# A change to a kernel

A Trainium2 kernel in Tile. Each change is traced through the code before it is run; then its result is given, and at the end why.

## The inputs

From the reference program:

~~~python
D_MODEL = 1024
BATCH = 1
SEQ = 1024
DEPTH = 1
DEC_BATCH = 8
DEC_SEQ = 16
PAST_LEN = 256
CHUNK = 64
D_SSM = 512
SSM_GROUP = 16
N_SSM_GROUPS = D_SSM // SSM_GROUP
SSM_STATE = 64
D_POOL = 256
POOL_WINDOWS = (2, 4, 8, 16)
N_POOL_GROUPS = len(POOL_WINDOWS)
POOL_GROUP = D_POOL // N_POOL_GROUPS
POOL_BUF = max(POOL_WINDOWS) - 1
N_MEM = 256
MEM_HEADS = 4
D_MEM = 256
MEM_HEAD_DIM = D_MEM // MEM_HEADS
D_MIX = D_SSM + D_POOL + D_MEM
N_BRANCH = 3
D_FF = 2816
CONV_W = 3
EPS = 1e-6
DT_MIN = 1e-3
DT_MAX = 1e-1
kernel_name = "hybrid_streaming_encoder_step"
F32 = jnp.float32
~~~

The reference program's inputs, by name, type and shape:

~~~text
x_prompt: float32 [1, 1024, 1024]
x_sample: float32 [8, 16, 1024]
mem_prompt: float32 [1, 256, 1024]
cache_mem_k: float32 [1, 8, 256, 4, 64]
cache_mem_v: float32 [1, 8, 256, 4, 64]
state_ssm_re: float32 [1, 8, 32, 64]
state_ssm_im: float32 [1, 8, 32, 64]
state_pool: float32 [1, 8, 15, 256]
state_conv: float32 [1, 8, 2, 2816]
g_pre1: float32 [1, 1024]
w_in: float32 [1, 1024, 1024]
ssm_lam_re: float32 [1, 32, 64]
ssm_lam_im: float32 [1, 32, 64]
ssm_log_dt: float32 [1, 32]
ssm_b_re: float32 [1, 32, 64, 16]
ssm_b_im: float32 [1, 32, 64, 16]
ssm_c_re: float32 [1, 32, 16, 64]
ssm_c_im: float32 [1, 32, 16, 64]
ssm_d: float32 [1, 512]
w_glu: float32 [1, 512, 512]
b_glu: float32 [1, 512]
w_pool: float32 [1, 4, 64, 64]
pool_scale: float32 [1, 256]
g_mem: float32 [1, 1024]
w_mem_k: float32 [1, 1024, 256]
w_mem_v: float32 [1, 1024, 256]
w_gate: float32 [1, 1024, 3072]
b_gate: float32 [1, 3072]
w_br_ssm: float32 [1, 512, 1024]
w_br_pool: float32 [1, 256, 1024]
w_br_mem: float32 [1, 256, 1024]
w_out: float32 [1, 1024, 1024]
g_post1: float32 [1, 1024]
g_pre2: float32 [1, 1024]
w_ffn_up: float32 [1, 1024, 5632]
w_dw: float32 [1, 3, 2816]
b_dw: float32 [1, 2816]
w_ffn_down: float32 [1, 2816, 1024]
g_post2: float32 [1, 1024]
~~~

## The kernel

This version passes the check below. Parts that the changes do not touch are left out, as marked.

~~~python
from contextlib import ExitStack
import concourse.bass as bass
import concourse.tile as tile
from concourse import mybir
from concourse.masks import make_identity
F32 = mybir.dt.float32
F32R = mybir.dt.float32r
I32 = mybir.dt.int32
AF = mybir.ActivationFunctionType
OP = mybir.AluOpType
AX = mybir.AxisListType
PSUM = bass.MemoryType.PSUM
DRAM = bass.MemoryType.DRAM
NT = 1152
NFF = 22
EPS = 1e-6
NSG = 6
V_GPRE1, V_GPRE2, V_GMEM, V_BGATE, V_BGLU = 0, 8, 16, 24, 48
V_PSCALE, V_D, V_WDW, V_BDW, V_GPOST1, V_GPOST2, V_N = 52, 54, 58, 124, 146, 154, 162
C_INV, C_INVW, C_E16, C_N = 0, 32, 34, 50
LOG2E = 1.4426950408889634
LN2_HI, LN2_LO = 0.693145751953125, 1.42860682030941723212e-6
INV2PI = 0.15915494309189535
PI2_1, PI2_2, PI2_3 = 6.28125, 1.93500518798828125e-3, 3.0199159819567e-7
RMAGIC = 12582912.0
class K:
    def __init__(self, tc, ctx, I, O, dbg=None):
        self.tc, self.nc, self.ctx, self.I, self.O = tc, tc.nc, ctx, I, O
        self.dbg = dbg or {}
        self.const = ctx.enter_context(tc.tile_pool(name="const", bufs=1))
        self.mp = ctx.enter_context(tc.tile_pool(name="m", bufs=9))
        self.raw = ctx.enter_context(tc.tile_pool(name="raw", bufs=3))
        self.w1 = ctx.enter_context(tc.tile_pool(name="w1", bufs=6))
        self.dram = ctx.enter_context(tc.tile_pool(name="dram", bufs=1, space=DRAM))
        self.ps = ctx.enter_context(tc.tile_pool(name="ps", bufs=4, space=PSUM))
    def pc(self):
        return self.ps.tile([128, 512], F32, tag="c", name="pc")
    def sm(self):
        return self.ps.tile([128, 512], F32, tag="s", name="ps")
    def mtile(self, shape, dt=F32, name="mt"):
        return self.mp.tile(shape, dt, tag="m", name=name)
    def rawtile(self, shape, name="rawt"):
        return self.raw.tile(shape, F32, tag="raw", name=name)
    def dump(self, name, ap):
        if name in self.dbg:
            self.nc.sync.dma_start(self.dbg[name], ap)
    def split(self, hi, lo, src, eng=None):
        nc = self.nc
        nc.scalar.activation(hi, src, AF.Copy)
        (eng or nc.vector).tensor_sub(lo, src, hi)
    def load_raw(self, src, shape=(128, 8, 128)):
        r = self.rawtile(list(shape))
        self.nc.sync.dma_start(r, src)
        return r
    def load_w(self, src, shape=(128, 8, 128), pool=None, tag="w", dst=None, r=None):
        pool = pool or self.w1
        if r is None:
            r = self.load_raw(src, shape)
        if dst is None:
            dst = [pool.tile(list(shape), F32R, tag=tag, name=n) for n in ("whi", "wlo")]
        self.split(dst[0], dst[1], r)
        return dst
    def rsqrt(self, pool, ss, n):
        nc = self.nc
        v = pool.tile([128, n], F32, tag="rs_v", name="rs_v", bufs=2)
        nc.vector.tensor_scalar(v, ss, 1.0 / 1024, EPS, op0=OP.mult, op1=OP.add)
        y = pool.tile([128, n], F32, tag="rs_y", name="rs_y", bufs=2)
        t = pool.tile([128, n], F32, tag="rs_t", name="rs_t", bufs=2)
# ... lines 69 to 76 left out
    def row_bcast(self, pool, rs, n, bank=None):
        nc = self.nc
        d = pool.tile([128, n, 128], F32, tag="tmp", name="diag")
        nc.vector.tensor_mul(d, self.ident[:, None, :].to_broadcast([128, n, 128]),
                             rs[:, :, None].to_broadcast([128, n, 128]))
        b = (self.sm() if bank is None else bank)[:, 0:n * 128]
        nc.tensor.matmul(b, self.ones, d.rearrange("p t n -> p (t n)"), start=True, stop=True)
        return b
    def mm3(self, out, whi, wlo, xhi, xlo, start, stop):
        nc = self.nc
        nc.tensor.matmul(out, whi, xhi, start=start, stop=False)
        nc.tensor.matmul(out, whi, xlo, start=False, stop=False)
        nc.tensor.matmul(out, wlo, xhi, start=False, stop=stop)
    def consts(self):
        nc, c = self.nc, self.const
        self.vec = c.tile([128, V_N], F32, name="vec")
        nc.scalar.dma_start(self.vec, self.I["vec"])
        self.cst = c.tile([128, C_N], F32, name="cst")
        nc.scalar.dma_start(self.cst, self.I["cst"])
        self.ident = c.tile([128, 128], F32, name="ident")
        make_identity(nc, self.ident)
        self.ones = c.tile([128, 128], F32, name="ones")
        nc.gpsimd.memset(self.ones, 1.0)
    def feat_split(self, x, hi, lo, col, ks):
        nc = self.nc
        for k in ks:
            g = self.vec[:, col + k:col + k + 1]
            nc.scalar.activation(hi[:, k, :], x[:, k, :], AF.Copy, scale=g)
            nc.vector.scalar_tensor_tensor(lo[:, k, :], x[:, k, :], g, hi[:, k, :], op0=OP.mult, op1=OP.subtract)
    def feat_rms(self, P, x, n, engs):
        nc = self.nc
        ss = self.sm()[:, 0:n]
        for a in range(4):
            sq = P.tile([128, 2, n * 128], F32, tag="sq", name="sq")
            xa = x[:, 2 * a:2 * a + 2]
            if engs[a] is nc.scalar:
                nc.scalar.activation(sq, xa, AF.Square)
            else:
                engs[a].tensor_mul(sq, xa, xa)
            for k in range(2):
                for t in range(n):
                    nc.tensor.matmul(ss[:, t:t + 1], sq[:, k, t * 128:t * 128 + 128], self.ones[:, 0:1],
                                     start=(a, k, t) == (0, 0, 0), stop=(a, k, t) == (3, 1, n - 1))
        return self.rsqrt(P, ss, n)
    def h_load(self, c):
        x = self.mtile([128, 8, 384], F32, "xT")
        for a in range(4):
            self.nc.sync.dma_start(x[:, 2 * a:2 * a + 2], self.I["xT"][c][:, 2 * a:2 * a + 2])
        return x
    def h_split(self, x):
        hi = self.mtile([128, 8, 384], F32R, "hhi")
        lo = self.mtile([128, 8, 384], F32R, "hlo")
        self.hhi.append(hi)
        self.hlo.append(lo)
        self.feat_split(x, hi, lo, V_GPRE1, range(8))
    def h_rms(self, P, c, x, engs):
        rs = self.feat_rms(P, x, 3, engs)
        self.nc.scalar.activation(self.rb[:, c, :], self.row_bcast(P, rs, 3), AF.Copy)
    def proj(self, w, c, nk, xhi, xlo, wk=0, bank=None):
        whi, wlo = w
        b = (self.pc() if bank is None else bank)[:, 0:384]
        for kt in range(nk):
            self.mm3(b, whi[:, wk + kt, :], wlo[:, wk + kt, :], xhi(kt, c), xlo(kt, c), kt == 0, kt == nk - 1)
        return b
    def hx(self):
        return (lambda kt, c: self.hhi[c][:, kt, :]), (lambda kt, c: self.hlo[c][:, kt, :])
    @staticmethod
    def ch(c):
        return slice(c * 384, c * 384 + 384)
    def z_tile(self, w, c):
        return self.proj(w, c, 8, *self.hx())
    def scaled(self, P, c, b):
        sg = P.tile([128, 384], F32, tag="sg", name="sg")
        self.nc.vector.tensor_mul(sg, b, self.rb[:, c, :])
        return sg
    @staticmethod
    def pieces(c):
        return (((0, 2, 0, 144, 0), (2, 1, 0, 96, 288)),
                ((2, 1, 96, 144, 0), (3, 2, 0, 144, 48), (5, 1, 0, 48, 336)),
                ((5, 1, 48, 144, 0), (6, 2, 0, 144, 96)))[c]
    def mem_load(self):
        x = self.mtile([128, 8, 256], F32, "mem")
        for a in range(2):
            self.nc.sync.dma_start(x[:, 4 * a:4 * a + 4], self.I["memT"][:, 4 * a:4 * a + 4])
        return x
    def mem_prep(self, P, x):
        nc = self.nc
        mhi = self.mtile([128, 8, 256], F32R, "mhi")
        mlo = self.mtile([128, 8, 256], F32R, "mlo")
        self.feat_split(x, mhi, mlo, V_GMEM, range(8))
        rs = self.feat_rms(P, x, 2, [nc.gpsimd] * 4)
        rsm = P.tile([128, 2], F32, tag="rsm", name="rsm")
        nc.vector.tensor_copy(rsm, rs)
        rbs = P.tile([128, 256], F32, tag="find", name="rbs")
        nc.scalar.activation(rbs, self.row_bcast(P, rsm, 2), AF.Copy)
        return mhi, mlo, rsm, rbs
    def mem_kv(self, P, mem, nm, ws):
        nc = self.nc
        mhi, mlo, rs, rbs = mem
        kvs = P.tile([128, 2, 256], F32, tag="tmp", name="kvs")
        kv = [self.sm()[:, 0:256] for _ in range(2)]
        for h in range(2):
            whi, wlo = ws[h]
            for o in range(2):
                sl = slice(o * 128, o * 128 + 128)
                for k in range(4):
                    kt = 4 * h + k
                    if nm == "mk":
                        self.mm3(kv[o], whi[:, k, sl], wlo[:, k, sl], mhi[:, kt, :], mlo[:, kt, :], kt == 0, kt == 7)
                    else:
                        self.mm3(kv[o], mhi[:, kt, sl], mlo[:, kt, sl], whi[:, k, :], wlo[:, k, :], kt == 0, kt == 7)
        for o in range(2):
            if nm == "mk":
                nc.vector.tensor_mul(kvs[:, o, :], kv[o], rbs)
            else:
                nc.scalar.activation(kvs[:, o, :], kv[o], AF.Copy, scale=rs[:, o:o + 1])
        nc.sync.dma_start(self.O[nm], kvs)
    def start(self, P, pair, done):
# ... lines 195 to 197 left out
        I = self.I
        V, G = nc.vector, nc.gpsimd
# ... lines 200 to 223 left out
    def ssm_params(self, P):
        nc = self.nc
        V = nc.vector
        self.pp = pp = P
        par = pp.tile([128, 3, 16], F32, name="par", tag="par")
# ... lines 229 to 231 left out
        def T(shape=(128, 16)):
            self.sm_n += 1
            return pp.tile(list(shape), F32, name=f"pr{self.sm_n}", tag=f"pr{self.sm_n}", bufs=1)
# ... lines 235 to 256 left out
        V.tensor_scalar(tn, th, INV2PI, RMAGIC, op0=OP.mult, op1=OP.add)
# ... lines 258 to 272 left out
        def cpow(dst, src, by):
            n = dst[1] - dst[0]
            d, s = slice(9 - dst[1], 9 - dst[0]), slice(9 - src[1], 9 - src[0])
            by = 8 - by
            br = PW[:, 0, by:by + 1, :].to_broadcast([128, n, 16])
            bi = PW[:, 1, by:by + 1, :].to_broadcast([128, n, 16])
            V.tensor_mul(t1[:, :n], PW[:, 0, s], br)
            V.tensor_mul(t2[:, :n], PW[:, 1, s], bi)
            V.tensor_sub(PW[:, 0, d], t1[:, :n], t2[:, :n])
            V.tensor_mul(t1[:, :n], PW[:, 0, s], bi)
            V.tensor_mul(t2[:, :n], PW[:, 1, s], br)
            V.tensor_add(PW[:, 1, d], t1[:, :n], t2[:, :n])
# ... lines 285 to 306 left out
        self.bc = bc = P.tile([128, 4, 16, 16], F32, tag="bc", name="bc")
        nc.sync.dma_start(bc, self.I["bc"])
        tm = P.tile([128, 576], F32, tag="tg", name="tm")[:, :512].rearrange("p (i b c) -> p i b c", i=2, b=16)
        G = nc.gpsimd
# ... lines 311 to 320 left out
        self.h0 = P.tile([128, 2, 16, 8], F32, tag="h0", name="h0")
        nc.sync.dma_start(self.h0, self.I["st"])
        self.fin = P.tile([128, 2, 16], F32, tag="fin", name="fin")
        self.find = P.tile([128, 2, 16, 8], F32, tag="find", name="find")
# ... lines 325 to 327 left out
    def ssm_table(self, P, q):
        V = self.nc.vector
        bq = slice(4 * q, 4 * q + 4)
        W = self.ar[2][:, 1024 * (q % 2):1024 * (q % 2) + 1024].rearrange("p (i b k) -> p i b k", i=2, b=4)
        for i in range(2):
            V.tensor_copy(W[:, i, :, 0], self.w8[i][:, bq])
        L = 1
        while L < 128:
            br = W[:, 0, :, L - 1:L].to_broadcast([128, 4, L])
            bi = W[:, 1, :, L - 1:L].to_broadcast([128, 4, L])
            a = P.tile([128, 256], F32, tag="tw", name="wa")[:, :4 * L].rearrange("p (b k) -> p b k", b=4)
            b = P.tile([128, 256], F32, tag="tw", name="wb")[:, :4 * L].rearrange("p (b k) -> p b k", b=4)
# ... lines 340 to 348 left out
    def ssm_prep(self, P, q):
        nc = self.nc
        G, V = nc.gpsimd, nc.vector
        bq = slice(4 * q, 4 * q + 4)
        PW = self.PW
        def pw(i, t0, n):
            return PW[:, i, t0:t0 + n, bq].rearrange("p t b -> p b t")[:, :, :, None].to_broadcast([128, 4, n, 16])
        def cf(a, n):
            return a[:, bq, None, :].to_broadcast([128, 4, n, 16])
        br, bi = cf(self.bb[:, 0], 8), cf(self.bb[:, 1], 8)
        BA = self.ar[2][:, 2048:3072].rearrange("p (i b t c) -> p i b t c", i=2, b=4, t=8)
        tm = P.tile([128, 576], F32, tag="tg", name="tg")[:, :512].rearrange("p (b t c) -> p b t c", b=4, t=8)
# ... lines 361 to 367 left out
        CA = P.tile([128, 2, 4, 9, 16], F32, tag="CA", name="CA")
        tm = P.tile([128, 576], F32, tag="tg", name="tg").rearrange("p (b t c) -> p b t c", b=4, t=9)
# ... lines 370 to 376 left out
        BAT = ar[:, 0:1024].rearrange("p (b i n) -> p b i n", b=4, i=2)
        for hb in range(2):
            pt = self.sm().rearrange("p (b i n) -> p b i n", b=2, i=2)
            for b in range(2):
                for i in range(2):
                    nc.tensor.transpose(pt[:, b, i, :], BA[:, i, 2 * hb + b].rearrange("p t c -> p (t c)"), self.ident)
            nc.scalar.activation(BAT[:, 2 * hb:2 * hb + 2], pt, AF.Copy)
        Cs = ar[:, 1024:2048].rearrange("p (b g n) -> p b g n", b=4, g=2)
# ... lines 385 to 390 left out
        for g in range(2):
            h = slice(64 * g, 64 * g + 64)
            for b in range(4):
                G.tensor_copy(Bd[h, :, b, :, 2 * b + g], self.bb[h, :, 4 * q + b, :])
        gp = self.sm()[:, 0:128]
        for b in range(4):
            for i in range(2):
                nc.tensor.matmul(gp, Bd[:, i, b].rearrange("p c g -> p (c g)"),
                                 CA[:, i, b, 1:9, :].rearrange("p t c -> p (t c)"),
                                 start=(b, i) == (0, 0), stop=(b, i) == (3, 1))
        gs = P.tile([128, 128], F32, tag="gs", name="gs")
        nc.scalar.activation(gs, gp, AF.Copy)
        e16 = self.cst[:, C_E16:C_E16 + 16]
        V.scalar_tensor_tensor(gs[:, 112:128], e16, self.vec[:, V_D + q:V_D + q + 1], gs[:, 112:128], op0=OP.mult, op1=OP.add)
        DG = self.DG[q]
        nc.sync.dma_start(DG[0:8].rearrange("s c (g d) -> (c g) s d", g=8), gs.rearrange("p (s c) -> p s c", s=8))
        Ts = P.tile([128, 8, 128], F32, tag="CA", name="Ts")
        nc.sync.dma_start(Ts, bass.AP(tensor=DG.tensor, offset=DG.offset, ap=[[128, 128], [2048, 8], [1, 128]]))
        Tq = ar[:, 2048:3072].rearrange("p (g n) -> p g n", g=8)
        nc.scalar.activation(Tq.rearrange("p g (o c) -> p g o c", o=8), Ts.rearrange("p o (g c) -> p g o c", g=8), AF.Copy)
        return BAT, Cs, Tq, self.ssm_table(P, q)
    def ssm_main(self, P, q, D, prep):
        nc = self.nc
        G, V = nc.gpsimd, nc.vector
        BAT, Cs, Tq, W = prep
        U = P.tile([128, 8, 144], F32, tag="U", name="U")
        nc.sync.dma_start(U, D.rearrange("j (c g) k -> (j c) g k", g=8))
        bq = slice(4 * q, 4 * q + 4)
        Sp = [self.sm().rearrange("p (b k) -> p b k", b=4) for _ in range(2)]
        Sd = self.sm()[:, 0:128].rearrange("p (i b k) -> p i b k", i=2, b=4)
        for i in range(2):
            for b in range(4):
                for g in range(2):
                    lt = BAT[:, b, i, 64 * g:64 * g + 64]
                    nc.tensor.matmul(Sp[i][64 * g:64 * g + 64, b, :], lt, U[:, 2 * b + g, 0:128],
                                     start=True, stop=True, tile_position=(0, 64 * g))
                    nc.tensor.matmul(Sd[64 * g:64 * g + 64, i, b, :], lt, U[:, 2 * b + g, 128:144],
                                     start=True, stop=True, tile_position=(0, 64 * g))
        Wr, Wi = W[:, 0], W[:, 1]
        def tmp(n=512, w=4):
            return P.tile([128, 576], F32, tag="tmp", name="tmp")[:, :n].rearrange("p (b k) -> p b k", b=w)
        Vt = P.tile([128, 2, 4, 128], F32, tag="V", name="V")
        a = tmp()
        V.tensor_mul(a, Wr, Sp[0])
        V.tensor_mul(Vt[:, 0], Wi, Sp[1])
        V.tensor_add(Vt[:, 0], Vt[:, 0], a)
        b_ = tmp()
        V.tensor_mul(b_, Wi, Sp[0])
        V.tensor_mul(Vt[:, 1], Wr, Sp[1])
        V.tensor_sub(Vt[:, 1], Vt[:, 1], b_)
        R = tmp()
# ... lines 442 to 444 left out
        Y = Vt
# ... lines 446 to 448 left out
        Xs = P.tile([128, 4, 2, 144], F32, tag="Xs", name="Xs")
        G.memset(Xs[:, :, :, 0:1], 0.0)
        for i in range(2):
            m1, m2 = tmp(), tmp()
            (G if i else V).tensor_mul(m1, Wi if i else Wr, Y[:, 0])
            V.tensor_mul(m2, Wr if i else Wi, Y[:, 1])
            op = OP.add if i else OP.subtract
            for g in range(2):
                h = slice(64 * g, 64 * g + 64)
                V.tensor_tensor(Xs[64 * i:64 * i + 64, :, g, 1:128], m1[h, :, 0:127], m2[h, :, 0:127], op=op)
            V.tensor_tensor(self.fin[:, i, bq], m1[:, :, 127], m2[:, :, 127], op=op)
        A8 = [self.PW[:, i, 0, bq, None].to_broadcast([128, 4, 8]) for i in range(2)]
        Sdv = Sd.rearrange("p i b (s k) -> p i b s k", k=2)
        prev = self.h0[:, :, bq, :]
        sm = P.tile([128, 4, 4, 8], F32, tag="sd", name="sd")
# ... lines 464 to 466 left out
        for k in range(2):
            t1, t2 = sm[:, 0], sm[:, 1]
            cur = sm[:, 2:4] if k == 0 else self.find[:, :, bq, :]
            for i in range(2):
                V.tensor_mul(t1, A8[0], prev[:, i])
                V.tensor_mul(t2, A8[1], prev[:, 1 - i])
                V.tensor_tensor(t1, t1, t2, op=OP.add if i else OP.subtract)
                V.tensor_add(cur[:, i], t1, Sdv[:, i, :, :, k])
            prev = cur
# ... lines 476 to 479 left out
        Yo = P.tile([128, 8, 144], F32, tag="Yo", name="Yo")
        for s in range(3):
            n = min(3, 8 - 3 * s)
            yp = self.sm()
            for g in range(3 * s, 3 * s + n):
                o = yp[:, (g - 3 * s) * 144:(g - 3 * s + 1) * 144]
                nc.tensor.matmul(o, Tq[:, g, :], U[:, g, :], start=True, stop=False)
                nc.tensor.matmul(o, Cs[:, g // 2, g % 2, :], Xs[:, g // 2, g % 2, :], start=False, stop=True)
            nc.scalar.activation(Yo[:, 3 * s:3 * s + n, :], yp[:, 0:144 * n].rearrange("p (g k) -> p g k", k=144),
                                 AF.Gelu_apprx_tanh)
        DY = self.dram.tile([8, 16, 8, 144], F32, tag="DY", name="DY", bufs=4)
        nc.sync.dma_start(DY.rearrange("o c g k -> (o c) g k"), Yo)
        return DY
    def ssm_out(self, P):
        nc = self.nc
        nc.scalar.dma_start(self.O["ssm_p"], self.fin)
        nc.scalar.dma_start(self.O["ssm_s"], self.find)
    def pool_load(self, P, pb):
        nc = self.nc
        E = P.tile([128, 8, 162], F32, tag="U", name="E")
        nc.gpsimd.memset(E[:, :, 0:2], 0.0)
        sp = P.tile([128, 8, 8, 2], F32, tag="pst", name="pst")
        nc.sync.dma_start(sp, self.I["pst"][pb])
        D = self.Dz[4 + pb].rearrange("j p k -> p j k")
        nc.sync.dma_start(E[:, :, 2:130], D[:, :, 0:128])
        dz = P.tile([128, 8, 16], F32, tag="pst", name="dz")
# ... lines 506 to 512 left out
    def shift_add(self, out, x, s, rows=slice(0, 128)):
        V = self.nc.vector
        if s < 8:
            V.tensor_add(out[rows, s:8, :], x[rows, s:8, :], x[rows, 0:8 - s, :])
            V.tensor_add(out[rows, 0:s, 1:162], x[rows, 0:s, 1:162], x[rows, 8 - s:8, 0:161])
        else:
            V.tensor_add(out[rows, :, 1:162], x[rows, :, 1:162], x[rows, :, 0:161])
    def pool_branch(self, P, pb, E):
        nc = self.nc
        V, G = nc.vector, nc.gpsimd
        def grow(src, s, rows=slice(0, 128)):
            t = P.tile([128, 8, 162], F32, tag={2: "Xs", 4: "Yo"}.get(s, "U"), name=f"S{s}")
            G.memset(t[rows, :, 0:1], 0.0)
            self.shift_add(t, src, s, rows)
            return t
        diff = P.tile([128, 8, 144], F32, tag="Xs" if pb else "Yo", name="diff")
        def fin(S, rows):
            w = self.cst[rows, C_INVW + pb:C_INVW + pb + 1]
            tab = self.cst[rows, C_INV + 16 * pb:C_INV + 16 * pb + 16].rearrange("p (j k) -> p j k", j=8)
            V.tensor_mul(S[rows, :, 2:4], S[rows, :, 2:4], tab)
            V.tensor_sub(diff[rows, :, 0:2], S[rows, :, 2:4], E[rows, :, 2:4])
            V.scalar_tensor_tensor(diff[rows, :, 2:128], S[rows, :, 4:130], w, E[rows, :, 4:130], op0=OP.mult, op1=OP.subtract)
            for k in range(2):
                V.scalar_tensor_tensor(diff[rows, :, 128 + k:144:2], S[rows, :, 132 + k:162:4], w,
                                       E[rows, :, 132 + k:162:4], op0=OP.mult, op1=OP.subtract)
        lo, hi = slice(0, 64), slice(64, 128)
        if pb == 0:
            s2 = grow(E, 1)
            s4 = grow(s2, 2, hi)
            fin(s2, lo)
            fin(s4, hi)
        else:
            s2 = grow(E, 1)
            s4 = grow(s2, 2)
            s8 = grow(s4, 4)
            s16 = grow(s8, 8, hi)
            fin(s8, lo)
            fin(s16, hi)
        df = diff.rearrange("p j k -> p (j k)")
        self.dump(f"diff{pb}", df)
        wp = P.tile([128, 128], F32, tag="gs", name="wp")
        nc.sync.dma_start(wp, self.I["w_pool"][pb])
        for c in range(3):
            b = self.sm()[:, 0:384]
            nc.tensor.matmul(b, wp, df[:, self.ch(c)], start=True, stop=True)
            yp = P.tile([128, 384], F32, tag="tmp", name="ypool")
            nc.scalar.activation(yp, b, AF.Copy, scale=self.vec[:, V_PSCALE + pb:V_PSCALE + pb + 1])
            nc.sync.dma_start(self.Dpool[pb][:, self.ch(c)], yp)
    def attention_decode(self, P):
        nc = self.nc
        cq = P.tile([128, 768], F32, tag="CA", name="cq")
# ... lines 564 to 568 left out
        for hp in range(2):
            qd = qdt[:, hp].rearrange("p j (b k) -> p b j k", k=2)
            for e in range(2):
                es = slice(64 * e, 64 * e + 64)
                nc.gpsimd.tensor_copy(Qbd[es, hp, :, e, :].rearrange("p b (j k) -> p b j k", k=2), qd[es])
        sc = [self.sm().rearrange("p (h m) -> p h m", h=2) for _ in range(2)]
        for b in range(8):
            if b % 2 == 0:
                ck = P.tile([128, 2, 2, 256], F32, tag="U", name="ck")
                nc.sync.dma_start(ck, self.I["ck"][b // 2])
            r = 32 * (b % 4)
            for hp in range(2):
                nc.tensor.matmul(sc[b // 4][r:r + 32, hp, :], Qbd[:, hp, b].rearrange("p e s -> p (e s)"),
                                 ck[:, b % 2, hp, :], start=True, stop=True, tile_position=(0, r))
        yield
        mx = P.tile([128, 4], F32, tag="mxd", name="mx")
# ... lines 585 to 587 left out
        rs = P.tile([128, 4], F32, tag="rsum", name="rsum")
        p = P.tile([128, 4, 256], F32, tag="bc", name="pd")
# ... lines 590 to 594 left out
        PT = P.tile([128, 4, 2, 128], F32, tag="V", name="PT")
        for a in range(2):
            t = self.sm().rearrange("p (h m l) -> p h m l", h=2, m=2)
            for h in range(2):
                for m in range(2):
                    nc.tensor.transpose(t[:, h, m, :], p[:, 2 * a + h, m * 128:(m + 1) * 128], self.ident)
            nc.vector.tensor_copy(PT[:, 2 * a:2 * a + 2], t)
        yield
        od = self.sm().rearrange("p (b h s) -> p b h s", b=8, h=2)
        for b in range(8):
            if b % 2 == 0:
                cv = P.tile([128, 2, 2, 256], F32, tag="U", name="cv")
                nc.sync.dma_start(cv, self.I["cv"][b // 2])
            for hp in range(2):
                for m in range(2):
                    nc.tensor.matmul(od[:, b, hp, :], cv[:, b % 2, m, hp * 128:hp * 128 + 128],
                                     PT[:, 2 * (b // 4) + hp, m, 32 * (b % 4):32 * (b % 4) + 32], start=m == 0, stop=m == 1)
        ot = P.tile([128, 2, 8, 16], F32, tag="tmp", name="otd")
# ... lines 613 to 620 left out
    def attention(self, P, pools):
# ... lines 622 to 630 left out
        r = P.tile([128, 2, 256], F32, tag="tmp", name="kr")
        nc.sync.dma_start(r, self.O["mk"])
        self.split(Kh, Kl, r)
        for hp in range(2):
            r = P.tile([128, 8, 128], F32, tag="U", name="qr")
            nc.sync.dma_start(r, self.Dq[hp].rearrange("p (j k) -> p j k", j=8)[:, :, 0:128])
            self.split(Qh[:, hp], Ql[:, hp], r)
        r = P.tile([128, 2, 2, 2, 64], F32, tag="tmp", name="vr")
# ... lines 639 to 643 left out
        sel = P.tile([4, 4, 128], F32R, tag="tg", name="sel")
        nc.vector.tensor_copy(sel, self.ident[0:4, 0:4, None].to_broadcast([4, 4, 128]))
        mx = P.tile([128, 8, 2, 2], F32, tag="mx", name="mx")
        mT = a1[0:4, 2048:3072].rearrange("p (j k) -> p j k", j=8)
        for j in range(8):
            sc = [self.sm().rearrange("p (h m) -> p h m", h=2) for _ in range(2)]
            for e in range(2):
                es = slice(64 * e, 64 * e + 64)
                for hp in range(2):
                    nc.tensor.matmul(sc[e][:, hp, :], Qh[es, hp, j, :], Kh[es, hp, :], start=True, stop=True)
                nc.vector.tensor_reduce(mx[:, j, e, :], sc[e], axis=AX.X, op=OP.max)
            if j == 3:
                next(dec)
        for g in range(2):
            t = self.sm()
            for j in range(4):
                nc.tensor.transpose(t[0:4, j * 128:j * 128 + 128], mx[:, 4 * g + j].rearrange("p e h -> p (e h)"), self.ident)
            nc.scalar.activation(mT[:, 4 * g:4 * g + 4], t[0:4].rearrange("p (j k) -> p j k", j=4), AF.Copy, scale=-1.0)
        next(dec)
        pools[0]()
        n = 0
        for g in range(2):
            gs = slice(4 * g, 4 * g + 4)
            for hp in range(2):
                yt = P.tile([128, 4, 128], F32, tag="tmp", name="yt")
                yf = yt.rearrange("p j k -> p (j k)")
                for e in range(2):
# ... lines 671 to 673 left out
                    for m in range(2):
                        s = self.sm()
                        ms = slice(128 * m, 128 * m + 128)
                        nc.tensor.matmul(s, Kh[es, hp, ms], Qh[es, hp, gs], start=True, stop=False)
                        nc.tensor.matmul(s, Kh[es, hp, ms], Ql[es, hp, gs], start=False, stop=False)
                        nc.tensor.matmul(s, Kl[es, hp, ms], Qh[es, hp, gs], start=False, stop=False)
                        nc.tensor.matmul(s, sel[:, 2 * e + hp, :], mT[:, gs], start=False, stop=True)
                        nc.scalar.activation(pT[:, m, :], s, AF.Exp, scale=0.125)
                    o = self.sm()
                    for m in range(2):
                        nc.tensor.matmul(o, va[:, m, 2 * hp + e, :], pT[:, m, :], start=m == 0, stop=m == 1)
                    nc.vector.reciprocal(yf[es], o[zs])
                    nc.vector.tensor_mul(yf[es], o[es], yf[es])
# ... lines 687 to 690 left out
    def phase1(self):
        nc, tc = self.nc, self.tc
        D = self.dram
        self.Dmem = D.tile([2, 128, NT], F32, name="Dmem")
        self.Dpool = D.tile([2, 128, NT], F32, name="Dpool")
        self.Dz = [D.tile([8, 128, 144], F32, name=f"Dz{m}") for m in range(6)]
        self.DG = [D.tile([16, 16, 128], F32, name=f"DG{q}") for q in range(4)]
        self.Dq = D.tile([2, 128, NT], F32, name="Dq")
        self.Dsg = D.tile([8 + NSG, 3, 128, 384], F32, name="Dsg")
        self.rbs = ExitStack()
        self.rb = self.rbs.enter_context(tc.tile_pool(name="rb", bufs=1)).tile([128, 3, 384], F32, name="rb")
        with ExitStack() as ctx:
            def pool(name, bufs):
                return ctx.enter_context(tc.tile_pool(name=name, bufs=bufs))
            P = _Multi(pool("p1", 1), {"U": pool("p1u", 2), "tmp": pool("p1m", 2), "sg": pool("p1s", 3),
                                       "tw": pool("p1w", 2), "pst": pool("p1t", 2)})
            P.alias = {"sq": "U"}
            def done(m, c, b):
                sg = self.scaled(P, c, b)
                if m >= 6:
                    nc.sync.dma_start(self.Dq[m - 6][:, self.ch(c)], sg)
                    return
                for j, n, k0, k1, col in self.pieces(c):
                    nc.sync.dma_start(self.Dz[m][j:j + n, :, k0:k1].rearrange("j p k -> p j k"),
                                      sg[:, col:col + n * (k1 - k0)].rearrange("p (j k) -> p j k", j=n))
            def z(m):
                w = self.load_w(self.I["w_in"][m])
                for c in range(3):
                    done(m, c, self.z_tile(w, c))
            zero = P.tile([128, 128], F32, tag="gs", name="zero")
# ... lines 721 to 723 left out
            self.pout = P.tile([128, 2, 8, 18], F32, tag="pout", name="pout")
# ... lines 725 to 735 left out
            def pools(pb):
                self.pool_branch(P, pb, self.pool_load(P, pb))
            self.attention(P, [lambda: pools(0), lambda: pools(1)])
            nc.sync.dma_start(self.O["pool"], self.pout)
            for f in range(8 + NSG):
                m = 8 + f if f < 8 else f - 8
                with tc.high_priority():
                    gw = self.load_w(self.I["w_gate"][m])
                for c in range(3):
                    b = self.proj(gw, c, 8, *self.hx())
                    with tc.high_priority():
                        nc.sync.dma_start(self.Dsg[f, c], self.gate(P, m, b, c))
    def gate(self, P, m, b, c):
        sg = self.scaled(P, c, b)
        self.nc.scalar.activation(sg, sg, AF.Sigmoid, bias=self.vec[:, V_BGATE + m:V_BGATE + m + 1])
        return sg
    def load_gate(self, P, f, c):
        sg = P.tile([128, 384], F32, tag="pl", name="sgl")
        self.nc.sync.dma_start(sg, self.Dsg[f, c])
        return sg
    def load_op(self, P, D, nk, c, ssm=False):
        op = []
        for k in range(nk):
            r = self.rawtile([128, 384], "br")
            if ssm:
                for j, n, k0, k1, col in self.pieces(c):
                    for i in range(n):
                        self.nc.sync.dma_start(r[:, col + 144 * i:col + 144 * i + k1 - k0],
                                               D[k][7 - j - i, :, :, k0:k1].rearrange("c g k -> (c g) k"))
            else:
                self.nc.sync.dma_start(r, D[k][:, self.ch(c)])
            op.append(self.split_op(P, r))
        return op
    def split_op(self, P, r):
        t = [P.tile([128, 384], F32R, tag="op", name=n) for n in ("ohi", "olo")]
        self.split(t[0], t[1], r)
        return t
    @staticmethod
    def opx(op):
        return (lambda kt, c: op[c][kt][0]), (lambda kt, c: op[c][kt][1])
    def glu(self, P, w, c):
# ... lines 777 to 779 left out
        for o in range(4):
            b = self.proj(w[o // 2], c, 4, lambda kt, c: y[kt][0], lambda kt, c: y[kt][1], wk=4 * (o % 2))
            sg = P.tile([128, 384], F32, tag="sg", name="sg")
            nc.scalar.activation(sg, b, AF.Sigmoid, bias=self.vec[:, V_BGLU + o:V_BGLU + o + 1])
            ys = P.tile([128, 384], F32, tag="pl", name="ys")
# ... lines 785 to 788 left out
    def branch(self, P, gw, bw, nk, wk, g, f, c, x):
        if gw is None:
            sg = self.load_gate(P, 8 + f, c)
        else:
            sg = self.gate(P, 8 * g + f, self.proj(gw, c, 8, *self.hx()), c)
        b = self.proj(bw, c, nk, *x, wk=wk, bank=self.sm())
        m = self.merged[c][:, f, :]
        if g == 2:
            self.nc.vector.tensor_mul(m, b, sg)
        else:
            self.nc.vector.tensor_mul(sg, b, sg)
            self.nc.gpsimd.tensor_add(m, m, sg)
    def phase_g(self):
        nc, tc = self.nc, self.tc
        with ExitStack() as ctx:
            def pool(name, bufs):
                return ctx.enter_context(tc.tile_pool(name=name, bufs=bufs, reuse_waits="tile"))
            P = _Multi(pool("gp", 1), {"op": pool("gop", 30), "sg": pool("gsg", 4), "pl": pool("gpl", 3)})
# ... lines 807 to 812 left out
            for f in range(8):
# ... lines 814 to 816 left out
                for c in range(3):
                    self.branch(P, gw, bw, 2, 4 * (f % 2), 2, f, c, om)
                    b = self.proj(bw, c, 2, *op, wk=4 * (f % 2) + 2, bank=self.sm())
                    sp = self.load_gate(P, f, c)
                    nc.vector.tensor_mul(sp, b, sp)
# ... lines 822 to 825 left out
            for f0 in range(0, 8, 2):
                gw = []
                for f in (f0, f0 + 1):
                    gw.append(None if f < NSG else self.load_w(self.I["w_gate"][f]))
                    if f == f0:
                        bw = self.load_w(self.I["w_brs"][f // 2])
                for f, c in ([(f, c) for f in (f0, f0 + 1) for c in range(3)] if f0 < 6 else
                             [(f, c) for c in range(3) for f in (f0, f0 + 1)]):
                    self.branch(P, gw[f - f0], bw, 4, 4 * (f - f0), 0, f, c, os)
    def phase_o(self):
        nc, tc = self.nc, self.tc
        V, G = nc.vector, nc.gpsimd
        self.Dx2 = self.dram.tile([3, 8, 128, 384], F32, name="Dx2")
        self.h2hi, self.h2lo = [], []
        with ExitStack() as ctx:
            def pool(name, bufs):
                return ctx.enter_context(tc.tile_pool(name=name, bufs=bufs, reuse_waits="tile"))
            P = _Multi(pool("o", 1), {"wm": pool("owm", 6), "sq": pool("osq", 2), "ssa": pool("oss", 2), "x": pool("ox", 4)})
            mh = []
            for c in range(3):
                hi = self.mtile([128, 8, 384], F32R, "mhi")
                lo = self.mtile([128, 8, 384], F32R, "mlo")
                for k in range(8):
                    self.split(hi[:, k, :], lo[:, k, :], self.merged[c][:, k, :])
                mh.append((hi, lo))
                if c == 0:
                    ws = [self.load_w(self.I["w_out"][f], pool=self.w1 if f < 3 else self.w2 if f < 5 else P,
                                      tag="wm" if f >= 5 else "w") for f in range(8)]
            def sumsq(f, src, ss):
                if f == 0:
                    nc.scalar.activation(ss, src, AF.Square)
                else:
                    sq = P.tile([128, 384], F32, tag="sq", name="sq")
                    nc.scalar.activation(sq, src, AF.Square)
                    G.tensor_add(ss, ss, sq)
            def rms_row(ss):
                s3 = self.sm()[:, 0:3]
                for t in range(3):
                    nc.tensor.matmul(s3[:, t:t + 1], ss[:, t * 128:t * 128 + 128], self.ones[:, 0:1], start=True, stop=True)
                return self.row_bcast(P, self.rsqrt(P, s3, 3), 3)
            for c in range(3):
                oT = self.merged[c]
                ss = P.tile([128, 384], F32, tag="ssa", name="ssa")
                for f in range(8):
                    b = self.proj(ws[f], c, 8, lambda kt, c: mh[c][0][:, kt, :], lambda kt, c: mh[c][1][:, kt, :])
                    nc.scalar.activation(oT[:, f, :], b, AF.Copy)
                    sumsq(f, b, ss)
                rb = rms_row(ss)
                ss2 = P.tile([128, 384], F32, tag="ssa", name="ss2")
                for f in range(8):
                    if f % 2 == 0:
                        x = P.tile([128, 2, 384], F32, tag="x", name="x")
                        nc.sync.dma_start(x, self.I["xT"][c][:, f:f + 2])
                    V.scalar_tensor_tensor(oT[:, f, :], oT[:, f, :], self.vec[:, V_GPOST1 + f:V_GPOST1 + f + 1], rb,
                                           op0=OP.mult, op1=OP.mult)
                    V.tensor_add(oT[:, f, :], oT[:, f, :], x[:, f % 2, :])
                    if f % 2:
                        nc.sync.dma_start(self.Dx2[c, f - 1:f + 1].rearrange("f p n -> p f n"), oT[:, f - 1:f + 1])
                    sumsq(f, oT[:, f, :], ss2)
                rb = rms_row(ss2)
                hi = self.mtile([128, 8, 384], F32R, "h2hi")
                lo = self.mtile([128, 8, 384], F32R, "h2lo")
                self.h2hi.append(hi)
                self.h2lo.append(lo)
                for f in range(8):
                    V.scalar_tensor_tensor(oT[:, f, :], oT[:, f, :], self.vec[:, V_GPRE2 + f:V_GPRE2 + f + 1], rb,
                                           op0=OP.mult, op1=OP.mult)
                    self.split(hi[:, f, :], lo[:, f, :], oT[:, f, :])
    def phase_f(self):
        nc, tc = self.nc, self.tc
        V, G = nc.vector, nc.gpsimd
        self.yacc = [self.mtile([128, 8, 384], F32, f"yacc{c}") for c in range(3)]
        hx = (lambda kt, c: self.h2hi[c][:, kt, :]), (lambda kt, c: self.h2lo[c][:, kt, :])
        with ExitStack() as ctx:
            def pool(name, bufs):
                return ctx.enter_context(tc.tile_pool(name=name, bufs=bufs, reuse_waits="tile"))
            P = _Multi(pool("f", 1), {"ax": pool("fa", 2), "act": pool("fact", 4), "cv": pool("fcv", 2)})
            P.alias = {"sq": "ax", "tmp": "cst"}
            cst = P.tile([128, NFF, 2, 8], F32, tag="cst", name="cstate")
            nc.sync.dma_start(cst, self.I["cstate"])
            stash = P.tile([128, NFF, 2, 17], F32, tag="stash", name="stash")
            class S:
                pass
            def begin(ff):
                s = S()
                s.ff = ff
                s.aw = self.load_w(self.I["w_up"][ff])
                s.gw = self.load_w(self.I["w_up"][NFF + ff])
                s.dw = None
                s.ax = P.tile([128, 10, 144], F32, tag="ax", name="ax")
                s.t = P.tile([128, NT], F32, tag="cv", name="cv")
                s.hi = None
                s.g = {}
                return s
            def wd(s, k):
                return self.vec[:, V_WDW + k * NFF + s.ff:V_WDW + k * NFF + s.ff + 1]
            def up_a(s, c):
                ab = self.proj(s.aw, c, 8, *hx)
                axf = s.ax.rearrange("p j k -> p (j k)")
                nc.scalar.activation(axf[:, 288 + c * 384:672 + c * 384], ab, AF.Copy)
                nc.scalar.activation(s.t[:, self.ch(c)], ab, AF.Identity, scale=wd(s, 2),
                                     bias=self.vec[:, V_BDW + s.ff:V_BDW + s.ff + 1])
            def conv(s):
                ax, t = s.ax, s.t
                axf = ax.rearrange("p j k -> p (j k)")
                G.tensor_copy(ax[:, 0:2, 1:144], ax[:, 8:10, 0:143])
                G.memset(ax[:, 0:2, 0:1], 0.0)
                G.tensor_copy(ax[:, 0:2, 128:144:2], cst[:, s.ff])
                G.tensor_copy(stash[:, s.ff], ax[:, 8:10, 127:144])
                V.scalar_tensor_tensor(t, axf[:, 0:1152], wd(s, 0), t, op0=OP.mult, op1=OP.add)
                V.scalar_tensor_tensor(t, axf[:, 144:1296], wd(s, 1), t, op0=OP.mult, op1=OP.add)
                nc.scalar.activation(t, t, AF.Gelu_apprx_tanh)
                s.dw = self.load_w(self.I["w_down"][s.ff], (128, 1024), pool=self.w2)
            def up_g(s, c):
                s.g[c] = self.proj(s.gw, c, 8, *hx)
            def act(s, c):
                if s.hi is None:
                    s.hi = P.tile([128, NT], F32R, tag="act", name="ahi")
                    s.lo = P.tile([128, NT], F32R, tag="act", name="alo")
                t, ch = s.t, self.ch(c)
                V.tensor_mul(t[:, ch], t[:, ch], s.g[c])
                self.split(s.hi[:, ch], s.lo[:, ch], t[:, ch])
            def down(ss, c, f):
                b = self.sm()[:, 0:384]
                fs = slice(f * 128, f * 128 + 128)
                for i, s in enumerate(ss):
                    self.mm3(b, s.dw[0][:, fs], s.dw[1][:, fs], s.hi[:, self.ch(c)], s.lo[:, self.ch(c)],
                             i == 0, i == len(ss) - 1)
                dst = self.yacc[c][:, f, :]
                if ss[0].ff == 0:
                    nc.scalar.activation(dst, b, AF.Copy)
                else:
                    V.tensor_add(dst, dst, b)
            def final_sum(c, last, fs=range(8)):
                y = self.yacc[c]
                if c not in sums:
                    sums[c] = self.sm()[:, 0:3]
                ss = sums[c]
                for f in fs:
                    down(last, c, f)
                    if f % 2 == 0:
                        sq = P.tile([128, 2, 384], F32, tag="sq", name="sq")
                    nc.scalar.activation(sq[:, f % 2], y[:, f, :], AF.Square)
                    k = f % 2
                    if c < 2:
                        if f % 2 == 0:
                            continue
                        G.tensor_add(sq[:, 0], sq[:, 0], sq[:, 1])
                        k = 0
                    for t in range(3):
                        nc.tensor.matmul(ss[:, t:t + 1], sq[:, k, t * 128:t * 128 + 128], self.ones[:, 0:1],
                                         start=t == 0 and f == (1 if c < 2 else 0), stop=(f, t) == (7, 2))
            def final_out(c):
                y = self.yacc[c]
                with tc.high_priority():
                    rb = self.row_bcast(P, self.rsqrt(P, sums[c], 3), 3, self.pc())
                order = tc.keep_in_program_order if c == 2 else lambda i: i
                add = None
                for f in range(8):
                    if f % 2 == 0:
                        if c < 2:
                            x2 = self.w1.tile([128, 2, 384], F32, tag="w", name="x2r")
                        elif f < 6:
                            x2 = self.rawtile([128, 2, 384], "x2r")
                        else:
                            x2 = P.tile([128, 2, 384], F32, tag="cv", name="x2r")
                        nc.sync.dma_start(x2, self.Dx2[c, f:f + 2].rearrange("f p n -> p f n"))
                    order(V.scalar_tensor_tensor(y[:, f, :], y[:, f, :], self.vec[:, V_GPOST2 + f:V_GPOST2 + f + 1], rb,
                                                 op0=OP.mult, op1=OP.mult))
                    if f % 2 == 0:
                        add = lambda f=f, x2=x2: order(V.tensor_add(y[:, f, :], y[:, f, :], x2[:, 0, :]))
                    else:
                        add()
                        G.tensor_add(y[:, f, :], y[:, f, :], x2[:, 1, :])
                    if c == 2 and f % 2:
                        nc.sync.dma_start(self.O["y"][c, f - 1], y[:, f - 1])
                        nc.sync.dma_start(self.O["y"][c, f], y[:, f])
                    elif f % 2:
                        nc.sync.dma_start(self.O["y"][c, f - 1:f + 1].rearrange("f p n -> p f n"), y[:, f - 1:f + 1])
            sums = {}
            s0, s1 = begin(0), begin(1)
            for c in range(2):
                up_a(s0, c)
            for c in range(2):
                up_g(s0, c)
            for c in range(2):
                up_a(s1, c)
            up_a(s0, 2)
            conv(s0)
            act(s0, 0)
            act(s0, 1)
            up_g(s0, 2)
            act(s0, 2)
            up_a(s1, 2)
            conv(s1)
            prev, cur = s0, s1
            for ff in range(1, NFF - 2):
                for c in range(3):
                    up_g(cur, c)
                    act(cur, c)
                nxt = begin(ff + 1)
                for c in range(3):
                    for f in range(8):
                        down([prev], c, f)
                for c in range(3):
                    up_a(nxt, c)
                conv(nxt)
# ... lines 1033 to 1036 left out
            conv(nxt)
            nc.sync.dma_start(self.O["conv"], stash)
            for c in range(3):
                for f in range(8):
                    down([prev], c, f)
            last = [cur, nxt]
            def gate(c):
                for s in last:
                    up_g(s, c)
                    act(s, c)
            gate(0)
            gate(1)
            final_sum(0, last)
            final_sum(1, last)
            gate(2)
            final_sum(2, last)
            for c in range(3):
                final_out(c)
class _Multi:
    def __init__(self, base, by_tag):
        self.base, self.by, self.alias = base, by_tag, {}
    def tile(self, shape, dt, tag=None, name=None, bufs=None):
        tag = self.alias.get(tag, tag)
        p = self.by.get(tag, self.base)
        kw = {"bufs": bufs} if bufs else {}
        return p.tile(shape, dt, tag=tag, name=name, **kw)
def emit(tc, I, O, dbg=None, stop=99):
    with ExitStack() as ctx:
# ... lines 1065 to 1074 left out
        with tc.tile_pool(name="w2", bufs=4, reuse_waits="tile") as w2:
# ... lines 1076 to 1080 left out
def _rows():
    import numpy as np
    r = np.zeros((8, 144), np.int64)
    for j in range(8):
        r[j, :128] = 8 * np.arange(128) + j
        k = np.arange(16)
        r[j, 128:] = 1024 + (k // 2) * 16 + 8 * (k % 2) + j
    return r.ravel()
def _layout(i):
# ... lines 1090 to 1099 left out
    def cols(v):
        return v.reshape(-1, 128).T
    o["vec"] = c(np.concatenate([
        cols(a["g_pre1"]), cols(a["g_pre2"]), cols(a["g_mem"]), cols(a["b_gate"]), cols(a["b_glu"][0][perm]),
        cols(a["pool_scale"]), cols(a["ssm_d"][0][perm]), cols(a["w_dw"]), cols(a["b_dw"]),
        cols(a["g_post1"]), cols(a["g_post2"])], axis=1))
    cst = np.zeros((128, C_N), f)
    for pb in range(2):
        for p in range(128):
            w = (2, 4, 8, 16)[pb * 2 + p // 64]
            cst[p, C_INVW + pb] = 1.0 / w
            for j in range(8):
                for k in range(2):
                    cst[p, C_INV + pb * 16 + j * 2 + k] = 1.0 / min(w, 8 * k + j + 1)
    cst[np.arange(128), C_E16 + np.arange(128) // 8] = 1.0
    o["cst"] = cst
    def wt(w):
        kk, m = w.shape
        return c(w.reshape(kk // 128, 128, m // 128, 128).transpose(2, 1, 0, 3))
    def grp(w, n):
        m = w.shape[0]
        return c(w.reshape(m // n, n, *w.shape[1:]).transpose(0, 2, 1, 3, 4).reshape(m // n, 128, n * w.shape[2], 128))
# ... lines 1122 to 1138 left out
    def gn(v):
        v = v.reshape(16, 128, *v.shape[2:])
        return v.swapaxes(0, 1)
# ... lines 1142 to 1156 left out
_OUT = {"y": (3, 8, 128, 384), "mk": (128, 2, 256), "mv": (128, 2, 256), "ssm_p": (128, 2, 16),
        "ssm_s": (128, 2, 16, 8), "pool": (128, 2, 8, 18), "conv": (128, NFF, 2, 17)}
def _unlayout(r):
# ... lines 1160 to 1165 left out
    def ung(v):
        v = v.swapaxes(0, 1)
        return v.reshape(32, 64, *v.shape[2:])
    sp = [c(ung(r["ssm_p"][:, i]))[None, None] for i in range(2)]
    ss = [c(ung(r["ssm_s"][:, i]).transpose(2, 0, 1))[None] for i in range(2)]
    pool = r["pool"]
    pp = pool[:, :, :, 0:2].transpose(3, 2, 1, 0).reshape(16, 256)[1:]
# ... lines 1173 to 1176 left out
    return (c(y[:1024])[None], c(y[1024:]).reshape(8, 16, 1024),
            c(mk).reshape(1, 1, 256, 4, 64), c(mv).reshape(1, 1, 256, 4, 64),
            sp[0], sp[1], ss[0], ss[1], c(pp)[None, None], c(pd)[None], c(cp)[None, None], c(cs)[None])
def kernel(**inputs):
    import concourse.bacc as bacc
    from concourse.bass_utils import run_bass_kernel_spmd
    nc = bacc.Bacc("TRN2", target_bir_lowering=False, num_devices=1)
    arrays = _layout(inputs)
    I = {n: nc.dram_tensor(f"in_{n}", a.shape, mybir.dt.from_np(a.dtype), kind="ExternalInput").ap()
         for n, a in arrays.items()}
    O = {n: nc.dram_tensor(f"out_{n}", s, F32, kind="ExternalOutput").ap() for n, s in _OUT.items()}
    with tile.TileContext(nc, schedule_with_timeline_sim=True) as tc:
        emit(tc, I, O)
    r = run_bass_kernel_spmd(nc, [{f"in_{n}": a for n, a in arrays.items()}], core_ids=[0])
    return _unlayout({n: r.results[0][f"out_{n}"] for n in _OUT})
~~~

## The check

Each version is built for the chip and then run in the instruction-level simulator with its race detector on. The run must end, and the outputs must be finite and agree with the reference within bounds. A version can fail by a data race, a semaphore race, a deadlock, NaN or inf, wrong values, a read of memory that it has not written, or a refusal by the build. The simulator fills memory that was never written with NaN and refuses most reads of bytes that still belong to an earlier tile. Tile gives a tile its slot at its first write; tiles of one tag take their slots in the order in which the code first writes them, while other ready work may be reordered; a deadlock over slots is found when the kernel is built.

## Change 1, to the kernel above

~~~diff
--- before.py
+++ after.py
@@ -900,7 +900,7 @@
             def pool(name, bufs):
                 return ctx.enter_context(tc.tile_pool(name=name, bufs=bufs, reuse_waits="tile"))
             P = _Multi(pool("f", 1), {"ax": pool("fa", 2), "act": pool("fact", 4), "cv": pool("fcv", 2)})
-            P.alias = {"sq": "ax", "tmp": "cst"}
+            P.alias = {"sq": "ax", "tmp": "fin"}
             cst = P.tile([128, NFF, 2, 8], F32, tag="cst", name="cstate")
             nc.sync.dma_start(cst, self.I["cstate"])
             stash = P.tile([128, NFF, 2, 17], F32, tag="stash", name="stash")
@@ -956,25 +956,26 @@
                     nc.scalar.activation(dst, b, AF.Copy)
                 else:
                     V.tensor_add(dst, dst, b)
-            def final_sum(c, last, fs=range(8)):
+            def final_sum(c, last):
                 y = self.yacc[c]
-                if c not in sums:
-                    sums[c] = self.sm()[:, 0:3]
-                ss = sums[c]
-                for f in fs:
+                sa = {}
+                sb = P.tile([128, 2, 384], F32, tag="stash", name="ssf")
+                for f in range(8):
                     down(last, c, f)
-                    if f % 2 == 0:
-                        sq = P.tile([128, 2, 384], F32, tag="sq", name="sq")
-                    nc.scalar.activation(sq[:, f % 2], y[:, f, :], AF.Square)
-                    k = f % 2
-                    if c < 2:
-                        if f % 2 == 0:
-                            continue
-                        G.tensor_add(sq[:, 0], sq[:, 0], sq[:, 1])
-                        k = 0
+                    i = 0
+                    if i not in sa:
+                        sa[i] = sb[:, i]
+                        nc.scalar.activation(sa[i], y[:, f, :], AF.Square)
+                        continue
+                    sq = P.tile([128, 384], F32, tag="sq", name="sq")
+                    nc.scalar.activation(sq, y[:, f, :], AF.Square)
+                    with tc.high_priority():
+                        (V if i else G).tensor_add(sa[i], sa[i], sq)
+                ss = sums[c] = self.sm()[:, 0:3]
+                for i in sa:
                     for t in range(3):
-                        nc.tensor.matmul(ss[:, t:t + 1], sq[:, k, t * 128:t * 128 + 128], self.ones[:, 0:1],
-                                         start=t == 0 and f == (1 if c < 2 else 0), stop=(f, t) == (7, 2))
+                        nc.tensor.matmul(ss[:, t:t + 1], sa[i][:, t * 128:t * 128 + 128], self.ones[:, 0:1],
+                                         start=(i, t) == (0, 0), stop=(i, t) == (len(sa) - 1, 2))
             def final_out(c):
                 y = self.yacc[c]
                 with tc.high_priority():
~~~

### Trace

1. Hunks, in order.
 - Hunk 1: `P.alias` in `phase_f` maps "tmp" to "fin" instead of "cst". This touches the `d` tile of `row_bcast` (`[128, 3, 128]` F32, 1536 B) and creates a tag "fin" in pool "f" (bufs=1). "cst" now holds only `cstate`.
 - Hunk 2a: `final_sum` loses `fs` and the early `sums[c]` allocation. It gains `sa = {}` and `sb` `[128, 2, 384]` on tag "stash" (bufs=1).
 - Hunk 2b: `i = 0` is fixed for all f. The first f squares into `sb[:, 0]`; the others square into `sq` `[128, 384]` (tag "sq", alias "ax", 2 slots) and add it on `G` at high priority.
 - Hunk 2c: `sums[c]` takes a PSUM "s" bank after the f loop. Three matmuls fill its columns 0..2.

2. Does anything in `phase_f` need "tmp" to be "cst"? The printed user is `row_bcast`, called from `final_out` with `P`, n=3 and bank `self.pc()`. `d` is fully written by `nc.vector.tensor_mul(d, ...)`, then read by one matmul. Three such tiles share one slot, and each is released by its matmul before the next is written. The matmul for c=0 needs only a "c" bank and `self.ones`, so nothing it waits on comes from the next `d`. `cst` stays live until the last `G.tensor_copy(ax[:, 0:2, 128:144:2], cst[:, s.ff])`, now with no other tile behind it.

3. Does the space still fit? The tags change as follows: "cst" goes from max(1408, 1536) to 1408; "fin" adds 1536; "stash" goes from 22*2*17*4 = 2992 to 2*384*4 = 3072.
 - Outer pools, from printed sizes: mp 9*12288 = 110592; raw 3*4096 = 12288; w1 6*4096 = 24576; w2 4*4096 = 16384; const 648+200+512+512 = 1872, about 1920 when padded to 32 B. The sum is 165760.
 - Phase f after the change: 1408 + 3072 + 1536 + ax 2*5760 = 11520 + act 4*4608 = 18432 + cv 2*4608 = 9216 + the three rsqrt tags 3*2*32 = 192. The sum is 45376.
 - The total is 211136 B. The Trainium skill's SBUF page gives about 208 KiB usable, so about 1,700 B remain.
 - `rb` (4608 B) comes from its own stack `self.rbs`. Its closing is in unseen lines of `emit`, but the passing phase f would already reach 209648 + 4608 = 214256 with it open, so it must be closed by then.
 - As a cross-check, `phase_o` needs wm 24576 + sq 3072 + ssa 3072 + x 12288 + tmp 1536 + 192 = 44736 with w2 also used, or 210496 B in all. `phase_g` needs 46080 + 6144 + 4608 = 56832 on top of const, mp, raw, w1 and `rb`: 210864 B even without w2. Both build in the passing version.
 - The new peak is only 272 B above that, and the remaining room covers it unless unseen lines of `emit` hold more than about 1,700 B.

4. Is the `stash` slot safe for `sb`? `stash` is written in each `conv` by `G.tensor_copy(stash[:, s.ff], ...)`, and its last reader is `nc.sync.dma_start(self.O["conv"], stash)`. That line is traced before `last = [cur, nxt]`, hence before any `final_sum`. No access to `stash` follows it. The first write of `sb` for c=0 is the Square activation at f=0, so it takes the slot after that DMA has read it. The DMA waits only on the convs, none of which depends on the final sums; the slot wait cannot close a cycle.

5. `final_sum(0)` by hand. f=0: `i = 0` is not in `sa`, so `sa[0] = sb[:, 0]` is written by Square, then `continue`. f=1: `sq` is written over all of `[128, 384]`, then `G.tensor_add(sa[0], sa[0], sq)`. f=4: the same with a fresh `sq`. f=7: the seventh add. `sa[0]` then holds the sum over the eight f of y², per partition and column. `sb[:, 1]` is never written; is it read? `for i in sa` yields only 0, and every use is `sb[:, 0]`, so the unwritten half stays untouched. `(V if i else G)` always selects `G`.

6. Are the adds ordered? Each reads `sq` after the scalar write and `sa[0]` after the previous add; Tile sees both tiles by access. High priority changes only choice among ready work. The GPSIMD page warns that consecutive Pool instructions do not synchronise cores, but here input and output have the same partitions, so each core reads only what it wrote. Operands are SBUF F32, never PSUM, so `G` is legal. `y[:, f, :]` is read by Square and later overwritten in `final_out`, an access pair Tile tracks.

7. Can the "ax" slots stall? Slots: 2. The last `s.ax` tiles end with `conv`, which precedes all of `final_sum`. Then 21 `sq` tiles follow, each freed by its own `G` add, which waits only on its Square and the preceding add. `sq` needs 1536 B of a 5760 B slot. Across c, `sb` number 1 waits for the three matmuls of c=0, traced earlier; those need one "s" bank.

8. PSUM "s" has four banks. The eight `down` banks of c=0 are each drained by `V.tensor_add(dst, dst, b)`. Then `sums[0]` holds one bank until `rsqrt` in `final_out(0)`. For c=1, three banks circulate; for c=2, two; after that `sums[2]` takes a third. At least one bank always remains, so no wait on `final_out` is forced. `row_bcast` takes a "c" bank, and those are drained by `act`.

9. Are the three sum columns right? For t=0, start is true and clears the bank's written bits; t=1 and t=2 have start false, and the PSUM page says a clear bit means overwrite. Nothing else writes the bank meanwhile. `stop=(0, 2)` falls at i=0, t=2, since `len(sa) - 1` is 0. The output at t is the partition sum of columns t*128..t*128+127, one value per token, which is what `rsqrt(P, sums[c], 3)` scales by 1/1024. Operand shapes: lhsT `[128, 128]`, rhs `[128, 1]`, both F32, as legal as before.

10. Names and calls: the printed calls `final_sum(0, last)`, `final_sum(1, last)` and `final_sum(2, last)` match the new signature, and `sums = {}` is set before them. Lines 1033 to 1036 are left out, but they precede `last`, so a call there with it is not possible.

11. Weighing: the only residual doubt is the SBUF total of step 3. The riskiest new access is `sb` in the slot of `stash`; it is closed by the `O["conv"]` DMA being the last access to `stash` and traced before `final_sum`. The arithmetic only regroups an fp32 sum of squares. The forecast is that the version passes.

Verdict before the run: it passes the check (chance of passing: 92 in 100).

### Result

The version passed the check.

## Why change 1 passed

A near version deadlocked:

~~~text
DeadlockException: Deadlock detected!
Tile sq_14456 (needed by I-14457, InstActivation from kernel.py::971) is waiting for a slot of tag 'ax' of pool 'fa' (bufs=2); all of that tag's slots are held by ssf_14436, ssf_14446.
If the tiles on a line above must be live at the same time, raise bufs= for their tag or give some of them another tag.
  line 1187, in kernel: with tile.TileContext(nc, schedule_with_timeline_sim=True) as tc:
~~~

From that version to this one:

~~~diff
--- before.py
+++ after.py
@@ -901,5 +901,5 @@
                 return ctx.enter_context(tc.tile_pool(name=name, bufs=bufs, reuse_waits="tile"))
             P = _Multi(pool("f", 1), {"ax": pool("fa", 2), "act": pool("fact", 4), "cv": pool("fcv", 2)})
-            P.alias = {"sq": "ax", "tmp": "cst", "act2": "ax"}
+            P.alias = {"sq": "ax", "tmp": "fin"}
             cst = P.tile([128, NFF, 2, 8], F32, tag="cst", name="cstate")
             nc.sync.dma_start(cst, self.I["cstate"])
@@ -959,16 +959,18 @@
             def final_sum(c, last):
                 y = self.yacc[c]
-                ss = sums[c] = self.sm()[:, 0:3]
                 sa = {}
+                sb = P.tile([128, 2, 384], F32, tag="stash", name="ssf")
                 for f in range(8):
                     down(last, c, f)
-                    i = f % 2 if c == 2 else 0
+                    i = 0
                     if i not in sa:
-                        sa[i] = P.tile([128, 384], F32, tag="act2", name="ssf")
+                        sa[i] = sb[:, i]
                         nc.scalar.activation(sa[i], y[:, f, :], AF.Square)
                         continue
                     sq = P.tile([128, 384], F32, tag="sq", name="sq")
                     nc.scalar.activation(sq, y[:, f, :], AF.Square)
-                    (V if i else G).tensor_add(sa[i], sa[i], sq)
+                    with tc.high_priority():
+                        (V if i else G).tensor_add(sa[i], sa[i], sq)
+                ss = sums[c] = self.sm()[:, 0:3]
                 for i in sa:
                     for t in range(3):
~~~

The place that could break most easily is tag "ax" with two slots, because `P.alias` sends every `sq` there. This version keeps it right with `sb = P.tile([128, 2, 384], F32, tag="stash", name="ssf")`. The accumulator must live until the last matmuls of its `final_sum`, so it stays out of "ax". Each `sq` then needs only its Square and its own `G` add before its slot is free. The "stash" slot is free by then, since `nc.sync.dma_start(self.O["conv"], stash)` is that tile's last access and is traced earlier.

The near version put the accumulators in `tag="act2"`, aliased to "ax", and used `i = f % 2 if c == 2 else 0`. At c = 2, f = 0 and f = 1 take one slot each, and f = 2 asks for a `sq`. The message shows this: `sq_14456`, needed by `I-14457`, waits while `ssf_14436` and `ssf_14446` hold both slots. The ids are 10 apart, which matches one trip of six matmuls, an add, two tiles and a Square. The accumulators free only after matmuls that need the later adds, so the wait is a cycle. For c = 0 and 1, one accumulator leaves one slot for `sq`.

The deciding rule, that tiles live at once cannot exceed `bufs`, comes from the message and the code.

The trace in hindsight. Step 7 decided it: each `sq` in "ax" is freed by its own add, and step 4 shows that the accumulator's slot is free. Step 3 is false in its sum: "210864 B even without w2" should be 210816 (153984 plus 56832), so "only 272 B above that" should be 320. Step 3 also leaves the old `stash` tile at 2992 B, where padding to 32 B gives 3008, so its 209648 and 214256 should be 209664 and 214272; its conclusion about `rb` stands. The 211136 B total recounts correctly. Step 3 also rested on left-out lines of `emit` and on `rb` being closed by then; the pass settles that the kernel fits when built. The pass also settles the slot, PSUM bank and reuse doubts of steps 4, 7 and 8, at the build and in the simulator only. A run on a chip is not run.

To carry over. When an accumulator moves into a tag that also serves the temporaries added to it, count the accumulators live at once against that tag's `bufs`, on the branch that uses most, and see that one slot is left for the temporary.
